# A change to a kernel

A Trainium2 kernel in Tile. Each change is traced through the code before it is run; then its result is given, and at the end why.

## The inputs

From the reference program:

~~~python
D_MODEL = 1024
BATCH = 1
SEQ = 256
DEPTH = 2
N_HEADS = 16
HEAD_DIM = 64
ATTN_DIM = N_HEADS * HEAD_DIM
ROT_DIM = HEAD_DIM // 4
ROPE_THETA = 500000.0
D_FF = 2816
FFN_RESIDUAL_WEIGHT = 0.5
N_A_LAYERS = DEPTH // 2
N_B_LAYERS = DEPTH - N_A_LAYERS
DILATION_PAIRS = ((128, 1), (512, 4), (2048, 16))
MOBA_BLOCK = 256
MOBA_TOPK = 3
MOBA_Q_CHUNK = 32
RMS_EPS = 1e-6
kernel_name = 'hybrid_dilated_moba_yoco'
_drawn_inputs = setup_inputs
def setup_inputs(seed: int = 0) -> dict:
    key = jax.random.key(seed)
    ks = jax.random.split(key, 18)
    f32 = jnp.float32
    def w(k, shape, fan_in):
        return jax.random.normal(k, shape, f32) * (fan_in ** -0.5)
    def gain(k, shape):
        return 1.0 + 0.02 * jax.random.normal(k, shape, f32)
    return {
        'x': jax.random.normal(ks[0], (BATCH, SEQ, D_MODEL), f32),
        'ffn1_norm': gain(ks[1], (DEPTH, D_MODEL)),
        'ffn1_w_gate': w(ks[2], (DEPTH, D_MODEL, D_FF), D_MODEL),
        'ffn1_w_up': w(ks[3], (DEPTH, D_MODEL, D_FF), D_MODEL),
        'ffn1_w_down': w(ks[4], (DEPTH, D_FF, D_MODEL), D_FF),
        'mix_norm': gain(ks[5], (DEPTH, D_MODEL)),
        'ffn2_norm': gain(ks[6], (DEPTH, D_MODEL)),
        'ffn2_w_gate': w(ks[7], (DEPTH, D_MODEL, D_FF), D_MODEL),
        'ffn2_w_up': w(ks[8], (DEPTH, D_MODEL, D_FF), D_MODEL),
        'ffn2_w_down': w(ks[9], (DEPTH, D_FF, D_MODEL), D_FF),
        'a_w_qkv': w(ks[10], (N_A_LAYERS, D_MODEL, 3 * ATTN_DIM), D_MODEL),
        'a_w_o': w(ks[11], (N_A_LAYERS, ATTN_DIM, D_MODEL), ATTN_DIM),
        'kv_norm': gain(ks[12], (D_MODEL,)),
        'kv_w': w(ks[13], (D_MODEL, 2 * ATTN_DIM), D_MODEL),
        'b_w_q': w(ks[14], (N_B_LAYERS, D_MODEL, ATTN_DIM), D_MODEL),
        'b_w_o': w(ks[15], (N_B_LAYERS, ATTN_DIM, D_MODEL), ATTN_DIM),
        'final_norm': gain(ks[16], (D_MODEL,)),
    }
def setup_inputs(seed=0):
    import zlib
    import numpy as np
    out = dict(_drawn_inputs(seed))
    spreads = {}
    factors = {'ffn1_norm': 4.464,
     'mix_norm': 6.527,
     'ffn2_norm': 5.076,
     'kv_norm': 8.0,
     'final_norm': 2.859}
    for name, (base, spread) in spreads.items():
        noise = np.random.default_rng([zlib.crc32(name.encode()), seed]).standard_normal(out[name].shape)
        drawn = base * np.exp(spread * noise) if base else spread * noise
        out[name] = __import__('jax').numpy.asarray(drawn.astype(out[name].dtype))
    for name, factor in factors.items():
        out[name] = (out[name] * factor).astype(out[name].dtype)
    return out
~~~

## The kernel

This version passes the check below. Parts that the changes do not touch are left out, as marked.

~~~python
from contextlib import ExitStack
import numpy as np
import concourse.bass as bass
import concourse.tile as tile
from concourse import mybir
from concourse.masks import make_identity
from concourse._compat import with_exitstack
F32 = mybir.dt.float32
F32R = mybir.dt.float32r
AF = mybir.ActivationFunctionType
ALU = mybir.AluOpType
P = 128
S = 256
NT = S // P
D = 1024
KD = D // P
F = 2816
KF = F // P
H = 16
DH = 64
HG = 4
NG = H // HG
ROT = 16
HALF = ROT // 2
Q = 32
LEAD = 4
EPS = 1e-6
SCALE = DH ** -0.5
BIG = 1e30
GAINS = [("ffn1_norm", 0), ("mix_norm", 0), ("ffn2_norm", 0), ("kv_norm", None),
         ("ffn1_norm", 1), ("mix_norm", 1), ("ffn2_norm", 1)]
LAST_O = ("o", H // 2 - 1)
GX = len(GAINS) * KD
HOMES = ("mk", "gf", "qk", "qk", "pT", "kx6", "kx4", "kx2", "kx0")
# ... lines 35 to 56 left out
def trunk(ctx: ExitStack, tc: tile.TileContext, a: dict, out: bass.AP):
    nc = tc.nc
    PS = bass.MemoryType.PSUM
    const = ctx.enter_context(tc.tile_pool(name="const", bufs=1))
    rawp = ctx.enter_context(tc.tile_pool(name="rawp", bufs=5))
    wp = ctx.enter_context(tc.tile_pool(name="wp", bufs=7))
    xp = ctx.enter_context(tc.tile_pool(name="xp", bufs=1))
    ap_ = ctx.enter_context(tc.tile_pool(name="ap", bufs=22))
    ep = ctx.enter_context(tc.tile_pool(name="ep", bufs=5))
    pp = ctx.enter_context(tc.tile_pool(name="pp", bufs=2))
    sp = ctx.enter_context(tc.tile_pool(name="sp", bufs=4))
    accp = ctx.enter_context(tc.tile_pool(name="accp", bufs=5, space=PS))
    trp = ctx.enter_context(tc.tile_pool(name="trp", bufs=3, space=PS))
    aside = ctx.enter_context(tc.tile_pool(name="aside", bufs=1, space=bass.MemoryType.DRAM))
    def atile(shape, dt=F32, name="a"):
        return ap_.tile(shape, dt, tag="a", name=name)
    def acc(name):
        return accp.tile([P, 512], F32, tag="acc", name=name)
    def flat(ap):
        return ap.rearrange("p c n -> p (c n)")
    def parts_of(hi, lo, src, scale=1.0, later=None):
        def rest():
            if isinstance(scale, float):
                return first, nc.vector.tensor_sub(lo, src, hi.bitcast(F32))
            return first, nc.vector.scalar_tensor_tensor(lo, src, scale, hi.bitcast(F32), op0=ALU.mult, op1=ALU.subtract)
        first = nc.scalar.activation(hi, src, AF.Copy, scale=scale)
        (later or (lambda call: call()))(rest)
    def etile(name, dt=F32):
        return ep.tile([P, S], dt, tag="e", name=name)
    def trt(name):
        return trp.tile([P, 512], F32, tag="tr", name=name)
    both = const.tile([P, GX + KD * S], F32, name="gains_hT")
    gT, hT = both[:, :GX], both[:, GX:].rearrange("p (k s) -> p k s", s=S)
    def load_x(engine, k, end):
        cols = slice(GX + k * S if k else 0, GX + end * S)
        engine.dma_start(both[:, cols], a["gains_xT"][:, cols])
    early = rawp.tile([P, 2, 2, 512], F32, tag="raw", name="raw_0")
# ... lines 94 to 101 left out
    mean = const.tile([P, 1], F32, name="mean")
    nc.vector.memset(mean, 1.0 / D)
    expo = const.tile([P, 1], F32, name="expo")
    nc.vector.memset(expo, -0.5)
    def table(func, after):
        scrap = sp.tile([P, 1], F32, tag="scrap", name="scrap")
        nc.scalar.activation(scrap, after, func, scale=0.0)
    table(AF.Silu, expo)
    ident = const.tile([P, P], F32, name="ident")
    make_identity(nc, ident)
    blocks_mean = const.tile([P, P], F32, name="blocks_mean")
    same = const.tile([P, Q], F32, name="same")
# ... lines 114 to 119 left out
    rot = const.tile([P, NT, 2, ROT], F32, name="rot")
    def load_mask(i):
        mask = xp.tile([P, 3 * P], F32, tag="mk", name=f"mask_{i}")
        nc.sync.dma_start(mask, a["masks"][i])
        return mask
    marks, loads = {}, []
    def queued(p):
        stack = ExitStack()
        for ins in marks.get(p, ()):
            stack.enter_context(tc.issue_after(ins.ins))
        return stack
    def unit(name, k, n, srcs, behind=()):
        raw = rawp.tile([P, k, n], F32, tag="raw", name=f"raw_{name}")
# ... lines 133 to 136 left out
        for j in range(0, k, 1024 // n):
            kk = min(1024 // n, k - j)
            wh = wp.tile([P, kk, n], F32R, tag="wh", name=f"wh_{name}_{j}")
            wl = wp.tile([P, kk, n], F32R, tag="wl", name=f"wl_{name}_{j}")
# ... lines 141 to 147 left out
    def rows(w, k0, k, c0, n):
        return w[k0 * P:(k0 + k) * P, c0:c0 + n].rearrange("(k p) n -> p k n", p=P)
    def product(accs, xh, xl, ws, first, last):
        for ac, (wh, wl) in zip(accs, ws):
            nc.tensor.matmul(ac, xh, wh, start=first, stop=False)
        for ac, (wh, wl) in zip(accs, ws):
            nc.tensor.matmul(ac, xh, wl, start=False, stop=False)
        for ac, (wh, wl) in zip(accs, ws):
            nc.tensor.matmul(ac, xl, wh, start=False, stop=last)
    def products_t(acs, wss, xs, first, last, between=None):
        for ac, ws in zip(acs, wss):
            for i, ((wh, wl), x) in enumerate(zip(ws, xs)):
                nc.tensor.matmul(ac, wh, flat(x), start=first and i == 0, stop=False)
            if between is not None:
                between()
                between = None
        for ac, ws in zip(acs, wss):
            for i, ((wh, wl), x) in enumerate(zip(ws, xs)):
                nc.tensor.matmul(ac[:, :S], wl, x[:, 0, :], start=False, stop=last and i == len(ws) - 1)
    twos = {}
    def gain(k, gi, name, tag="x"):
        if tag == "x":
            if k % 2 == 0:
                twos[name] = xp.tile([P, 2, 2, S], F32R, tag=f"xx{k // 2}", name=f"x_{name}_{k}")
            x = twos[name][:, k % 2]
        else:
            x = xp.tile([P, 2, S], F32R, tag=f"{tag}{k}", name=f"x_{name}_{k}")
        g = gT[:, gi * KD + k:gi * KD + k + 1]
        parts_of(x[:, 0, :], x[:, 1, :], hT[:, k, :], g)
        return x
    def by_token(xs):
        return [lambda k, t=t: tuple(xs[k][:, i, t * P:(t + 1) * P] for i in range(2)) for t in range(NT)]
    class Norm:
        def __init__(self, gi, name):
            self.gi, self.name, self.x, self.late, self.col, self.row = gi, name, [], [], None, None
        def block(self, k):
            self.scale(k)
            self.square(k)
        def scale(self, k):
            self.x.append(gain(k, self.gi, self.name))
        def square(self, k):
            if k % 2:
                self.two_squares(k - 1)
        def two_squares(self, k):
            sq = atile([P, 2, S], name=f"sq_{self.name}_{k}")
            nc.scalar.activation(sq, hT[:, k:k + 2, :], AF.Square)
            if k:
                nc.vector.tensor_add(self.two, self.two, sq)
            else:
                self.two = sq
            if k == KD - 2:
                self.ss = sp.tile([P, S], F32, tag="ss", name=f"ss_{self.name}", bufs=1)
                nc.vector.tensor_add(self.ss, self.two[:, 0], self.two[:, 1])
        def finish(self):
            ps = trt(f"col_{self.name}")
            for t in range(NT):
                nc.tensor.matmul(ps[:, t:t + 1], self.ss[:, t * P:(t + 1) * P], mean, start=True, stop=True)
            v = sp.tile([P, NT], F32, tag="var", name=f"v_{self.name}")
            marks[self.name] = [nc.vector.tensor_scalar_add(v, ps[:, :NT], EPS)]
            r = sp.tile([P, NT], F32, tag="rms", name=f"c_{self.name}")
            nc.gpsimd.tensor_tensor(r, v, expo.to_broadcast([P, NT]), op=ALU.pow)
            self.col = [r[:, t:t + 1] for t in range(NT)]
        def fold(self):
            turned = etile(f"t_{self.name}")
            nc.vector.transpose(turned, self.ss)
            self.part = sp.tile([P, S // Q], F32, tag="part", name=f"part_{self.name}")
            nc.vector.tensor_reduce(self.part, turned.rearrange("p (c j) -> p c j", j=Q), axis=mybir.AxisListType.X,
                                    op=ALU.add)
        def gather(self):
            ps = trt(f"row_{self.name}")[:, :S // Q]
            nc.tensor.matmul(ps, blocks_mean, self.part, start=True, stop=True)
            v = sp.tile([P, S // Q], F32, tag="vars", name=f"w_{self.name}")
            marks[self.name] = [nc.vector.tensor_scalar_add(v, ps, EPS)]
            self.root = sp.tile([P, S // Q], F32, tag="root", name=f"d_{self.name}")
            nc.gpsimd.tensor_tensor(self.root, v, expo.to_broadcast([P, S // Q]), op=ALU.pow)
        def total(self):
            def small(n):
                return sp.tile([P, S // Q], F32, tag="small", name=f"{n}_{self.name}", bufs=6)
            half, pair, quarter, all_, self.var = [small(n) for n in ("half", "pair", "quarter", "all", "w")]
            for to, of in ((0, 1), (1, 0)):
                nc.scalar.activation(half[to * DH:(to + 1) * DH], self.part[of * DH:(of + 1) * DH], AF.Copy)
            nc.vector.tensor_add(pair, self.part, half)
            for to in range(P // Q):
                of = to ^ 1
                nc.scalar.activation(quarter[to * Q:(to + 1) * Q], pair[of * Q:(of + 1) * Q], AF.Copy)
            nc.vector.tensor_add(all_, pair, quarter)
            marks[self.name] = [nc.vector.tensor_scalar(self.var, all_, 1.0 / D, EPS, op0=ALU.mult, op1=ALU.add)]
        def rooted(self):
            self.root = sp.tile([P, S // Q], F32, tag="root", name=f"d_{self.name}")
            nc.gpsimd.tensor_tensor(self.root, self.var, expo.to_broadcast([P, S // Q]), op=ALU.pow)
        def columns(self):
            r = sp.tile([P, NT], F32, tag="rms", name=f"c_{self.name}")
            for b in range(P // Q):
                own = slice(b * Q, (b + 1) * Q)
                nc.gpsimd.tensor_copy(r[own], self.root[own, b::P // Q])
            self.col = [r[:, t:t + 1] for t in range(NT)]
        def no_product(self):
            self.fold()
            self.total()
            self.rooted()
            self.columns()
        def halved(self):
            half = sp.tile([P, NT], F32, tag="half", name=f"h_{self.name}")
            for t in range(NT):
                nc.gpsimd.tensor_scalar(half[:, t:t + 1], self.col[t], 0.5, None, op0=ALU.mult)
            return [half[:, t:t + 1] for t in range(NT)]
        def spread(self):
            self.row = sp.tile([P, S], F32, tag="row", name=f"r_{self.name}", bufs=1)
            nc.vector.transpose(self.row.rearrange("p (c j) -> p c j", j=Q),
                                self.root.rearrange("p (c o) -> p c o", o=1).to_broadcast([P, S // Q, Q]))
        def xs(self):
            return by_token(self.x)
    class Agenda:
        def __init__(self):
            self.now, self.calls = 0.0, []
        def after(self, wait, call, *args):
            self.calls.append((self.now + wait, call, args))
            self.calls.sort(key=lambda c: c[0])
        def soon(self, call):
            self.after(0.7, call)
        def run_next(self):
            at, call, args = self.calls.pop(0)
            self.now = max(self.now, at)
            call(*args)
        def run(self, steps):
            for cost in steps:
                if cost is None:
                    self.run_next()
                    continue
                self.now += cost
                while self.calls and self.calls[0][0] <= self.now:
                    self.run_next()
    class Pieces:
        def __init__(self, specs, beside):
            self.specs, self.raws, self.parts, self.rest, self.behind = specs, [], [], [], None
            self.beside = list(beside)
        def load(self, u):
            while len(self.raws) <= min(u, len(self.specs) - 1):
                name, k, n, srcs = self.specs[len(self.raws)]
                raw = rawp.tile([P, k, n], F32, tag="raw", name=f"raw_{name}")
                for dst, src in srcs:
                    loads.append(nc.sync.dma_start(raw if dst is None else raw[:, :, dst], src))
                self.raws.append(raw)
                for call in self.beside[len(self.raws) - 1:len(self.raws)]:
                    call()
        def split(self, i):
            end = 2 * len(self.specs)
            while len(self.parts) <= min(i, end - 1):
                m = len(self.parts)
                u, j = divmod(m, 2)
                self.load(u + 2)
                name, k, n, _ = self.specs[u]
                k //= 2
                raw = self.raws[u][:, j * k:j * k + k]
                wh, wl = [wp.tile([P, k, n], F32R, tag=tag, name=f"{tag}_{name}_{j}") for tag in ("wh", "wl")]
                nc.scalar.activation(wh, raw, AF.Copy)
                self.parts.append([(wh[:, r, :], wl[:, r, :]) for r in range(k)])
                self.rest.append(lambda wl=wl, raw=raw, wh=wh: nc.vector.tensor_sub(wl, raw, wh.bitcast(F32)))
                with queued(self.behind):
                    while len(self.rest) > (m < end - 1):
                        self.rest.pop(0)()
        def __getitem__(self, i):
            return self.get(i)
        def get(self, i, lead=LEAD):
            self.split(i + lead)
            return self.parts[i]
    def joined(ac, name, s=None):
        s = etile(f"j_{name}") if s is None else s
        nc.scalar.activation(s, ac[:, S:], AF.Copy)
        nc.vector.tensor_add(s, ac[:, :S], s)
        return s
    def quarter_sums(x, hi, lo, name):
        q = atile([P, 4, P], name=f"q_{name}")
        x = x.rearrange("p a (t n) -> p (a t) n", n=P)
        nc.vector.tensor_sub(q[:, :2], x[:, 0::3], x[:, 1:2].to_broadcast([P, 2, P]))
        nc.vector.tensor_add(q[:, 2], q[:, 1], x[:, 0])
        nc.vector.tensor_sub(q[:, 3], x[:, 2], q[:, 2])
        rest = []
        parts_of(hi, lo, flat(q), later=rest.append)
        return rest
    def ffn_blocks(name, wg, wu, norm, first=None, beside=(), sums=None, queue=()):
        blocks, pairs, rest = [], {}, []
        def weights(f, n):
            j = 2 * f + 2 * (n == "u")
            return unit(f"{name}_{n}{f}", KD, S, [(None, rows(wu if n == "u" else wg, 0, KD, f * P, S))], queue[j:j + 2])
        def both(f, pair):
            acs = [acc(f"{name}_{n}{f}") for n in "gu"]
            cols = slice(f % 2 * P, (f % 2 + 1) * P)
            products_t(acs, [[(wh[:, cols], wl[:, cols]) for wh, wl in w] for w in pair], norm.x, True, True)
            return acs
        def four(f, pair):
            acs = [(trt if n == "u" and (i or f % 4) else acc)(f"{name}_{n}{f + i}") for n in "gu" for i in range(2)]
            cols = [slice(i * P, (i + 1) * P) for i in range(2)]
            products_t(acs, [[(wh[:, c], wl[:, c]) for wh, wl in w] for w in pair for c in cols], norm.x, True, True)
            return acs
        def close(f, gate, up, g=None, u=None):
            g = joined(gate, f"{name}_g{f}") if g is None else g
            nc.vector.tensor_mul(g, g, norm.row)
            nc.scalar.activation(g, g, AF.Silu)
            u = joined(up, f"{name}_u{f}") if u is None else u
            pair = f // 2
            if sums is not None and pair in sums:
                if f % 2 == 0:
                    pairs[pair] = atile([P, 2, S], name=f"act2_{name}_{f}")
                prod = pairs[pair][:, f % 2]
            else:
                prod = g
            nc.vector.tensor_mul(prod, g, u)
            x = atile([P, 2, S], F32R, name=f"act_{name}_{f}")
            parts_of(x[:, 0], x[:, 1], prod)
            while rest:
                rest.pop(0)()
            if prod is not g and f % 2:
                rest.extend(quarter_sums(pairs.pop(pair), *sums[pair], f"{name}_{f}"))
            blocks.append(x)
            latest.append(x)
        done = []
        def close_all():
            if done and norm.row is None:
                norm.spread()
                if norm.col is None:
                    norm.columns()
            for i, (f, *args) in enumerate(done[2:], 2):
                if len(args) == 2:
                    done[i] = early_joined(f, args)
            for args in done[:2]:
                close(*args)
            del done[:2]
        def early_joined(f, acs):
            return (f, *acs, *[joined(ac, f"{name}_{n}{f}", atile([P, 2, S], name=f"j_{name}_{n}{f}")[:, 0])
                               for n, ac in zip("gu", acs)])
        def opening():
            acs = [[(trt if 2 * i + j < 3 else acc)(f"{name}_{n}{i}") for j, n in enumerate("gu")] for i in range(4)]
            parts = []
            def split(raw, k, cols=slice(0, 512), by=2):
                wh, wl = parts[k]
                for i in range(0, 2, by):
                    nc.scalar.activation(wh[:, i:i + by, cols], raw[:, i:i + by, cols], AF.Copy)
                nc.vector.tensor_sub(wl[:, :, cols], raw[:, :, cols], wh[:, :, cols].bitcast(F32))
            def step(fs, *ks):
                sums = [(i, n) for i in fs for n in range(2)]
                wss = [[(wh[:, n, i * P:(i + 1) * P], wl[:, n, i * P:(i + 1) * P]) for wh, wl in parts[ks[0]:ks[-1] + 1]]
                       for i, n in sums]
                products_t([acs[i][n] for i, n in sums], wss, norm.x[ks[0]:ks[-1] + 1], ks[0] == 0, ks[-1] == KD - 1,
                           norm.gather if fs[0] == 3 else None)
            for k in range(KD):
                if k % 2 == 0:
                    raws = rawp.tile([P, 2, 2, 512], F32, tag="raw", name=f"raw_{k}") if k else early
                raw = raws[:, k % 2]
                parts.append([wp.tile([P, 2, 512], F32R, tag=tag, name=f"{tag}_0_{k}") for tag in ("wh", "wl")])
# ... lines 398 to 451 left out
    def left_sums(pairs, homes):
        sums, halves = {}, []
        assert len(pairs) <= len(homes)
        for i, home in zip(pairs, homes):
            if home in ("mk", "gf"):
                parts = xp.tile([P, 2, 512], F32R, tag=home, name=f"left_{i}")
                sums[i] = (parts[:, 0], parts[:, 1])
            elif home == "qk":
                if not halves:
                    both = ap_.tile([P, 2, 2, 512], F32R, tag=home, name=f"left_{i}", bufs=2)
                    halves += [both[:, 0], both[:, 1]]
                parts = halves.pop(0)
                sums[i] = (parts[:, 0], parts[:, 1])
            elif home == "pT":
                sums[i] = tuple(pp.tile([P, 512], F32R, tag=home, name=f"left_{i}_{j}") for j in range(2))
            else:
                sums[i] = tuple(xp.tile([P, 512], F32R, tag=f"{home[:2]}{int(home[2]) + j}", name=f"left_{i}_{j}")
                                for j in range(2))
        return sums
    latest = []
    class RightSums:
        def __init__(self, name, w, groups):
            self.kept, self.copies, self.moves = {}, [], []
            rows_of = w.rearrange("(i k p) (c n) -> k c p i n", k=2, p=P, n=512)
            for pairs in groups:
                m, step = len(pairs), max(pairs[-1] - pairs[0], 1)
                home = aside.tile([P, m, 4, 512], F32, tag=f"right_{name}{pairs[0]}", name=f"right_{name}{pairs[0]}")
                s00, s01, s10, s11 = [rows_of[k, c][:, pairs[0]:pairs[-1] + 1:step] for k in range(2) for c in range(2)]
                a, c, d, b = [home[:, :, j] for j in range(4)]
                self.copies += [(a, s00), (c, s11), (b, s11), (d, s10)]
                self.moves += [(a, s01), (c, s01), (b, a), (d, b)]
                self.kept.update({i: home[:, j] for j, i in enumerate(pairs)})
        def copy(self):
            if self.copies:
                with tc.issue_after(loads[-1].ins):
                    nc.sync.dma_start(*self.copies.pop(0))
        def add(self):
            if self.moves:
                to, of = self.moves.pop(0)
                nc.gpsimd.dma_start(to, of, accum_op=ALU.add)
        def paced(self):
            scrap = sp.tile([P, 1], F32, tag="scrap", name="scrap")
            mark = nc.gpsimd.tensor_copy(scrap, latest[-1][:, 0, 0:1].bitcast(F32))
            with tc.issue_after(mark.ins):
                self.add()
    class MadeSums:
        def __init__(self, name, w, pairs):
            home = aside.tile([P, len(pairs), 4, 512], F32, tag=f"made_{name}", name=f"made_{name}")
            self.w, self.name, self.todo, self.ready = w, name, list(enumerate(pairs)), []
            self.home, self.kept = home, {i: home[:, j] for j, i in enumerate(pairs)}
        def load(self):
            j, i = self.todo.pop(0)
            parts = [atile([P, 512], name=f"made_{self.name}{i}_{n}") for n in range(4)]
            with tc.issue_after(loads[-1].ins):
                for n, part in enumerate(parts):
                    k, c = divmod(n, 2)
                    nc.sync.dma_start(part, self.w[(2 * i + k) * P:(2 * i + k + 1) * P, c * 512:(c + 1) * 512])
            self.ready.append((j, parts))
        def make(self):
            j, (b11, b12, b21, b22) = self.ready.pop(0)
            nc.vector.tensor_add(b11, b11, b12)
            nc.vector.tensor_add(b12, b22, b12)
            nc.vector.tensor_add(b22, b11, b22)
            nc.vector.tensor_add(b21, b22, b21)
            for n, part in enumerate((b11, b12, b21, b22)):
                nc.gpsimd.dma_start(self.home[:, j, n], part)
    def made(sums, loads_at, makes_at):
        calls = {}
        for at in loads_at:
            calls.setdefault(at, []).append(sums.load)
        for at in makes_at:
            calls.setdefault(at, []).insert(0, sums.make)
        return {at: lambda run=run: [call() for call in run] for at, run in calls.items()}
    def spaced(copies, adds):
        calls = {}
        for at, sums in copies:
            calls.setdefault(at, []).append(sums.copy)
        for at, sums in adds:
            calls.setdefault(at, []).append(sums.paced)
        return {at: lambda run=run: [call() for call in run] for at, run in calls.items()}
    def together(*tables):
        calls = [dict(enumerate(t)) if not isinstance(t, dict) else t for t in tables]
        def run(f):
            for t in calls:
                if f in t:
                    t[f]()
        return [lambda f=f: run(f) for f in range(KF // 2)]
    def ffn(name, layer, which, norm, after, first=None, beside=(), homes=HOMES, fast=(), queue=(), kept={}, calls={}):
        wg, wu, wd = (a[f"ffn{which}_w_{n}"][layer] for n in ("gate", "up", "down"))
        sums = left_sums(fast, homes)
        blocks = ffn_blocks(name, wg, wu, norm, first, together(beside, calls), sums, queue)
        if which == 1:
            table(AF.Exp, blocks[-1][:, 0, 0:1].bitcast(F32))
        down(f"{name}_d", wd, blocks, sums, kept, norm.halved(), after)
    def quartered(name, w, acts, sums, kept, collected, tail=2):
        blocks = [[tuple(x[:, i, t * P:(t + 1) * P] for i in range(2)) for x in acts] for t in range(NT)]
        c11, c12, m1, m5, m7 = [acc(f"dn_{name}_{n}") for n in ("11", "12", "m1", "m5", "m7")]
        c21, m6, c22 = [trt(f"dn_{name}_{n}") for n in ("21", "m6", "22")]
        begun = set()
        def add(n, ac, x, ws, last=False):
            product([ac], *x, [ws], n not in begun, last)
            begun.add(n)
        def split(n, src):
            k = src.shape[1]
            wh, wl = [wp.tile([P, k, 512], F32R, tag=tag, name=f"{tag}_{name}_{n}") for tag in ("wh", "wl")]
            nc.scalar.activation(wh, src, AF.Copy)
            nc.vector.tensor_sub(wl, src, wh.bitcast(F32))
            return [(wh[:, i, :], wl[:, i, :]) for i in range(k)]
        def load(i):
            raw = rawp.tile([P, 4, 512], F32, tag="raw", name=f"raw_{name}_{i}")
            if i in kept:
                nc.sync.dma_start(raw[:, :2], rows(w, 2 * i, 2, 0, 512))
                nc.sync.dma_start(raw[:, 2], w[(2 * i + 1) * P:(2 * i + 2) * P, 512:])
                right = rawp.tile([P, 4, 512], F32, tag="raw", name=f"raw_{name}_{i}r")
                nc.sync.dma_start(right, kept[i])
                b11, b21 = split(f"{i}a", raw[:, :2])
                b22, = split(f"{i}b", raw[:, 2:3])
                ta, tc = split(f"{i}c", right[:, :2])
                td, tb = split(f"{i}d", right[:, 2:])
                return b11, b21, b22, ta, tc, tb, td
            nc.sync.dma_start(raw.rearrange("p (k c) n -> p k (c n)", k=2), rows(w, 2 * i, 2, 0, D))
            if i not in sums:
                return split(f"{i}a", raw[:, :2]) + split(f"{i}b", raw[:, 2:])
            n = 2 * (sorted(set(sums) - set(kept)).index(i) % 2)
            ac, bd = [xp.tile([P, 2, 512], F32, tag=f"xx{n + j}", name=f"sum_{name}_{i}{('ac', 'bd')[j]}") for j in range(2)]
            nc.vector.tensor_add(ac, raw[:, 0::3], raw[:, 1:2].to_broadcast([P, 2, 512]))
            nc.vector.tensor_add(bd[:, 0], ac[:, 0], raw[:, 3])
            nc.vector.tensor_add(bd[:, 1], bd[:, 0], raw[:, 2])
            b11, b21 = split(f"{i}a", raw[:, 0::2])
            b22, = split(f"{i}b", raw[:, 3:])
            ta, tc = split(f"{i}c", ac)
            tb, td = split(f"{i}d", bd)
            return b11, b21, b22, ta, tc, tb, td
        def fast(i, ws):
            b11, b21, b22, ta, tc, tb, td = ws
            l7, l5, l6, l3 = [tuple(v[:, j * P:(j + 1) * P] for v in sums[i]) for j in range(4)]
            x = [[blocks[t][2 * i + k] for k in range(2)] for t in range(NT)]
            last = i == max(sums)
            for n, ac, left, right in (("1", m1, x[0][0], b11), ("11", c11, x[0][1], b21), ("12", c12, l3, b22),
                                       ("5", m5, l5, ta), ("7", m7, l7, tc), ("6", m6, l6, tb),
                                       ("21", c21, x[1][1], td)):
                add(n, ac, left, right, last and len(n) == 1)
        def collect():
            a, b, c, d = [atile([P, 512], name=f"co_{name}_{n}") for n in "abcd"]
            nc.scalar.activation(a, m1, AF.Copy)
            nc.vector.tensor_sub(b, m6, a)
            nc.vector.tensor_sub(c, m7, b)
            nc.vector.tensor_sub(b, b, m5)
            nc.vector.scalar_tensor_tensor(d, m5, -1.0, c, op0=ALU.mult, op1=ALU.subtract)
            return [[a, b], [c, d]]
        quarters = [[("11", c11), ("12", c12)], [("21", c21), ("22", c22)]]
        pairs = KF // 2
        ahead, held = [load(0)], []
        for i in range(pairs):
# ... lines 606 to 608 left out
            if i in sums:
                fast(i, ws)
                if i == max(sums):
                    collected(collect())
            elif i < pairs - tail:
                for k in range(2):
                    for t in range(NT):
                        for c in range(2):
                            add(*quarters[t][c], blocks[t][2 * i + k], ws[2 * k + c])
            else:
                held += [(2 * i + k, ws[2 * k:2 * k + 2]) for k in range(2)]
        def close(t, c, cols=slice(0, 512), ac=None, between=None):
            n = quarters[t][c][0] if ac is None else "end"
            whole = quarters[t][c][1] if ac is None else ac
            to = whole[:, :cols.stop - cols.start]
            for j, (k, ws) in enumerate(held):
                add(n, to, blocks[t][k], tuple(v[:, cols] for v in ws[c]), k == KF - 1)
                if between is not None and j == len(held) - 2:
                    between()
            return whole
        return close
    def down(name, w, acts, sums, kept, cols, norm):
        outs = []
        def collected(shared):
            for t in range(NT):
                for part in shared[t]:
                    nc.scalar.activation(part, part, AF.Copy, scale=cols[t])
            outs.extend(shared)
        close = quartered(name, w, acts, sums, kept, collected)
        def turn(c, half):
            tr = trt(f"dt_{name}_{c}_{half}")
            for i in range(2):
                for t in range(NT):
                    at = i * S + t * P
                    nc.tensor.transpose(tr[:, at:at + P], outs[t][c][:, (2 * half + i) * P:(2 * half + i + 1) * P], ident)
            d = 4 * c + 2 * half
            h = hT[:, d:d + 2, :]
            nc.vector.tensor_add(h, tr.rearrange("p (k s) -> p k s", s=S), h)
            for i in range(2):
                norm.block(d + i)
        def turn_first():
            for half in range(2):
                turn(0, half)
        for c in range(2):
            for t in range(NT):
                ac = close(t, c, between=turn_first if (t, c) == (0, 1) else None)
                nc.vector.scalar_tensor_tensor(outs[t][c], ac, cols[t], outs[t][c], op0=ALU.mult, op1=ALU.add)
        norm.late += [lambda half=half: turn(1, half) for half in range(2)]
    def down_last(name, w, acts, sums, kept, h, cols, part, after):
        def collected(shared):
            for t in range(NT):
                for c in range(2):
                    nc.vector.scalar_tensor_tensor(h[t][c], shared[t][c], cols[t], h[t][c], op0=ALU.mult, op1=ALU.add)
        close = quartered(name, w, acts, sums, kept, collected)
        for t in range(NT):
            for c in range(2):
                n = 512 if (t, c) != (1, 1) else S
                ac = close(t, c, slice(0, n))
                nc.vector.scalar_tensor_tensor(h[t][c], ac, cols[t], h[t][c], op0=ALU.mult, op1=ALU.add)
                part(t, slice(c * 512, c * 512 + n))
            if t:
                end = close(1, 1, slice(S, 512), acc(f"dn_{name}_end")[:, :S])
                hc = h[1][1][:, S:]
                nc.vector.scalar_tensor_tensor(hc, end, cols[t], hc, op0=ALU.mult, op1=ALU.add)
                part(t, slice(512 + S, 1024), True)
            after(t)
    def out_t(name, pieces, base, blocks, norm, queue, tail=3):
        accs = [acc(f"ot_{name}_{i}") for i in range(KD // 2)]
        def step(i, k, ws):
            wh, wl = ws
            for j in range(2):
                d = slice((2 * i + j) * P, (2 * i + j + 1) * P)
                ac = accs[i][:, j * S:(j + 1) * S]
                hi, lo = blocks[k][:, 0, :], blocks[k][:, 1, :]
                nc.tensor.matmul(ac, wh[:, d], hi, start=k == 0 and j == 0, stop=False)
                nc.tensor.matmul(ac, wh[:, d], lo, start=False, stop=False)
                nc.tensor.matmul(ac, wl[:, d], hi, start=False, stop=k == KD - 1 and j == 1)
        for k in range(KD - tail):
            with queued(queue.get(k)):
                ws = pieces.get(base + k, 3)[0]
            while len(blocks) <= k:
                yield None
            for i in range(KD // 2):
                step(i, k, ws)
                yield 0.72
        held = [(k, pieces[base + k][0]) for k in range(KD - tail, KD)]
        while len(blocks) < KD:
            yield None
        for i in range(KD // 2):
# ... lines 698 to 705 left out
    def rotate(v, t, name):
        n = v.shape[1]
        cs = rot[:, t, 0:1, :].to_broadcast([P, n, ROT])
        sn = rot[:, t, 1:2, :].to_broadcast([P, n, ROT])
        ta = sp.tile([P, n, ROT], F32, tag="rota", name=f"ra_{name}", bufs=2)
        tb = sp.tile([P, n, ROT], F32, tag="rotb", name=f"rb_{name}", bufs=2)
        nc.vector.tensor_mul(ta, v[:, :, :ROT], cs)
        nc.vector.tensor_mul(tb[:, :, :HALF], v[:, :, HALF:ROT], sn[:, :, :HALF])
        nc.vector.tensor_mul(tb[:, :, HALF:], v[:, :, :HALF], sn[:, :, HALF:])
        nc.vector.tensor_add(v[:, :, :ROT], ta, tb)
    def attention(agenda, operands, mask, name, blocks, idle):
# ... lines 717 to 719 left out
        def scores(pairs):
            qk, _ = operands(pairs[0] // (HG // 2))
            heads = [(p, i) for p in pairs for i in range(2)]
            ps = [(acc if n > 2 else trt)(f"s_{name}{p}_{i}") for n, (p, i) in enumerate(heads)]
            for n, (q, k) in enumerate(((0, 0), (0, 1), (1, 0))):
                for to, (p, i) in zip(ps, heads):
                    b, own = p % (HG // 2), owns[i]
                    nc.tensor.matmul(to[:, segs[1]], qk[own, q, b, 1], qk[own, k, 2 + b].rearrange("p t n -> p (t n)"),
                                     start=n == 0, stop=n == 2)
            for to, (p, i) in zip(ps, heads):
# ... lines 730 to 735 left out
            for n, (to, (p, i)) in enumerate(zip(ps, heads)):
                nm = sp.tile([P, NT], F32, tag="nm", name=f"nm_{name}{p}_{i}", bufs=8)
                ls = sp.tile([P, NT], F32, tag="ls", name=f"ls_{name}{p}_{i}", bufs=8)
# ... lines 739 to 747 left out
        def soften(sm, nm, ls):
            for t, seg in enumerate(segs):
                nc.scalar.activation(sm[:, seg], sm[:, seg], AF.Exp, bias=nm[:, t:t + 1], scale=-1.0,
                                     accum_out=ls[:, t:t + 1])
            agenda.after(1.3, scale, sm, ls)
        def scale(sm, ls):
            nc.vector.reciprocal(ls, ls)
            for t, seg in enumerate(segs):
                done = nc.gpsimd.tensor_scalar(sm[:, seg], sm[:, seg], ls[:, t:t + 1], None, op0=ALU.mult)
            scaled.append(done)
            with tc.issue_after(done.ins):
                for call in idle.get(len(scaled), ()):
                    call()
        def turned(p, i, n):
            if n == 0:
                trs[p, i] = trt(f"pt_{name}{p}_{i}")
            nc.tensor.transpose(trs[p, i][:, n * P:(n + 1) * P], sms[p, i][:, n * P:(n + 1) * P], ident)
        def turn(p, i, begun=0):
            for n in range(begun, 3):
                turned(p, i, n)
            tr = trs[p, i][:, :3 * P]
            pT = pTs[p, i] = pp.tile([P, 2, 3 * P], F32R, tag="pT", name=f"pT_{name}{p}_{i}")
            hi = nc.scalar.activation(pT[:, 0], tr, AF.Copy)
            def rest():
                marks[p] = [hi, nc.vector.tensor_sub(pT[:, 1], tr, pT[:, 0].bitcast(F32))]
            agenda.soon(rest)
# ... lines 774 to 799 left out
        def values_on(p):
            values(p, True)
        def close(p, s, acs):
            for own, ac in zip(owns, acs):
                nc.vector.tensor_add(s[own], ac[:DH], s[own])
            x = atile([P, 2, S], F32R, name=f"oT_{name}{p}")
            def split():
                parts_of(x[:, 0], x[:, 1], s, later=lambda low: agenda.soon(lambda: marks.update({("o", p): low()})))
            agenda.soon(split)
            agenda.after(1.5, arrived, x)
        def arrived(x):
            blocks.append(x)
            if len(blocks) == KD:
                table(AF.Silu, x[:, 0, 0:1].bitcast(F32))
        return scores, turn, values, values_on
    def mixer(name, segs, plan, wo, mask, after, queue={}, beside=(), idle={}):
        n = HG * DH
        blocks, heads, qks, vss = [], {}, {}, {}
# ... lines 818 to 829 left out
        def column(norm):
            if norm is segs[0][0]:
                norm.finish()
            else:
                norm.no_product()
            pieces.behind = norm.name
# ... lines 836 to 840 left out
        scores, turn, values, values_on = attention(agenda, lambda g: (qks[g], vss.get(g)), mask, name, blocks, idle)
        def turns(p):
            for i in range(2):
                turn(p, i)
        def turn_in(g, t):
            if t == 0:
                qks[g] = ap_.tile([P, 2, 4, NT, P], F32R, tag="qk", name=f"qk_{name}{g}", bufs=2)
# ... lines 848 to 854 left out
            if t == NT - 1:
                for wait, step, p in plan[g]:
                    agenda.after(wait, {"s": scores, "t": turns, "v": values, "vt": values_on}[step], p)
        def evacuate(i, t, r, ac, parts):
            at, turned = 0, []
# ... lines 860 to 864 left out
            for kind, _, _, c, first in parts:
                for j in range(c // n):
# ... lines 867 to 874 left out
                    at += n
            for g in sorted(set(turned)):
                if ("q", g, t) in heads and ("k", g, t) in heads:
                    agenda.after(4.4 - 0.8 * t if i == 0 else 3.2, turn_in, g, t)
        def projections():
            for i, (norm, x, parts) in enumerate(segs):
                acs = [acc(f"{''.join(part[0] for part in parts)}_{name}{i}_{t}") for t in range(NT)]
                for k0 in range(0, KD, 4):
                    for t in range(NT):
# ... lines 884 to 887 left out
                        if k0 + 4 == KD:
                            agenda.after(0.6 if norm.col is None else 0.0,
                                         lambda t=t, i=i, norm=norm, ac=acs[t], parts=parts:
                                         evacuate(i, t, norm.col[t], ac, parts))
        agenda.run(projections())
        agenda.run(out_t(f"{name}o", pieces, base, blocks, after, queue))
    def first(k):
        if k % 2 == 0:
            load_x(nc.sync, k, k + 2 if k else 1)
        n0.scale(k)
    n0, n1, n2 = Norm(0, "n0"), Norm(1, "n1"), Norm(2, "n2")
    n3, n5, n6 = Norm(4, "n3"), Norm(5, "n5"), Norm(6, "n6")
    f10, f20, f11, f21 = [RightSums(name, w, groups) for name, w, groups in (
        ("f10_d", a["ffn1_w_down"][0], ((1, 3), (5, 7))),
        ("f20_d", a["ffn2_w_down"][0], ((2, 4), (6, 8))),
        ("f11_d", a["ffn1_w_down"][1], ((1, 3), (5, 7))),
        ("f21_d", a["ffn2_w_down"][1], ((1, 2), (4, 5), (7, 8))))]
    calls_f10 = spaced([(at, f10) for at in (2, 2, 3, 3, 4, 4, 5, 5)], [(at, f10) for at in (3, 4, 5, 6, 7, 8, 9, 9)])
    ffn("f10", 0, 1, n0, n1, first, fast=(1, 2, 3, 4, 5, 6, 7), kept=f10.kept, calls=calls_f10)
    nc.sync.dma_start(rot, a["rot"].rearrange("t p c n -> p t c n"))
    mask = load_mask(0)
    xs = n1.xs()
    w, n = a["a_w_qkv"][0], HG * DH
    qk = [(n1, xs, [("q", w, g * n, n, g), ("k", w, H * DH + g * n, n, g)]) for g in range(NG)]
    v = [(n1, xs, [("v", w, 2 * H * DH + g * n, 2 * n, g)]) for g in (0, 2)]
    def steps(g, first, *at):
        return [(first, "s", (2 * g, 2 * g + 1))] + [(wait, step, 2 * g + i)
                                                     for wait, step, i in zip(at, "tvtv", (0, 0, 1, 1))]
    def joined_steps(g, first, *at):
        return [(first, "s", (2 * g, 2 * g + 1))] + [(wait, step, 2 * g + i)
                                                     for wait, step, i in zip(at, ("t", "vt", "v"), (0, 0, 1))]
    def ending(at, apart=2.6):
        return [(at, "t", 4)] + [(at + apart * i + 2.1, "vt" if i < 3 else "v", 4 + i) for i in range(4)]
    mixer("a", [qk[0], v[0], qk[1], qk[2], qk[3], v[1]],
          [steps(0, 3.0, 11.0, 14.5, 16.5, 19.3), steps(1, 3.0, 11.0, 13.8, 16.5, 19.3), steps(2, 3.0),
           [(4.0, "s", (6, 7))] + ending(8.4)],
          a["a_w_o"][0], mask, n2, {3: 4, 4: 5}, beside=[lambda: None] * 2 + [f20.copy] * 12, idle={4: [f20.add] * 2, 8: [f20.add], 12: [f20.add], 16: [f20.add] * 3})
    calls_f20 = spaced([(at, f11) for at in range(4, 8)], [(1, f20)] + [(at, f11) for at in range(6, 10)])
    m20 = MadeSums("f20_d", a["ffn2_w_down"][0], (0, 3, 7))
    ffn("f20", 0, 2, n2, n3, fast=tuple(range(9)), queue=(6, 7) + (LAST_O,) * 6, kept=m20.kept | f20.kept,
        calls=calls_f20, beside=together(made(m20, (0, 1, 2), (1, 2, 3))))
    kx = []
    calls_f11 = spaced([(at, f11) for at in range(1, 5)], [(at, f11) for at in range(2, 10, 2)])
    ffn("f11", 1, 1, n3, n5, homes=HOMES[:5]+("qk","qk"), fast=(1, 2, 3, 4, 5, 6, 7),
        beside=[lambda k=k: kx.append(gain(k, 3, "kx", "kx")) for k in range(KD)], kept=f11.kept, calls=calls_f11)
    mask = load_mask(1)
    xkv, xq = by_token(kx), n5.xs()
    wq, wkv = a["b_w_q"][0], a["kv_w"]
    kv = [(n3, xkv, [("k", wkv, g * n, n, g), ("v", wkv, H * DH + g * n, n, g)]) for g in range(2)]
    q = [(n5, xq, [("q", wq, g * n, 2 * n, g)]) for g in (0, 2)]
    k2, v2 = [(n3, xkv, [(kind, wkv, c0 + 2 * n, 2 * n, 2)]) for kind, c0 in (("k", 0), ("v", H * DH))]
    mixer("b", [kv[0], q[0], kv[1], k2, q[1], v2],
          [joined_steps(0, 3.0, 11.0, 15.5, 19.8), joined_steps(1, 4.0, 12.4, 16.5, 20.7), [],
           steps(2, 2.2) + [(7.0, "s", (6, 7))] + ending(9.4, 2.7)],
          a["b_w_o"][0], mask, n6, {3: 4}, beside=[lambda: None] * 2 + [f21.copy] * 12, idle={4: [f21.add], 8: [f21.add] * 2, 16: [f21.add] * 3})
    gfin = xp.tile([P, D], F32, tag="gf", name="gfin")
    nc.sync.dma_start(gfin, a["final_norm"].rearrange("(o d) -> o d", o=1).to_broadcast([P, D]))
    calls_f21 = spaced([], [(at, f21) for at in range(1, 7)])
    sums = left_sums((1, 2, 3, 4, 5, 6, 7, 8), ("mk", "kx4", "kx6", "qk", "qk", "pT","qk","qk"))
    h = [[xp.tile([P, 512], F32, tag=f"kx{2 * t + c}", name=f"h_{t}_{c}") for c in range(2)] for t in range(NT)]
    def turn_h(t, c):
        tr = trt(f"h_{t}_{c}")
        for k in range(4):
            nc.tensor.transpose(tr[:, k * P:(k + 1) * P], hT[:, 4 * c + k, t * P:(t + 1) * P], ident)
        nc.scalar.activation(h[t][c], tr, AF.Copy)
    turns = [lambda t=t, c=c: turn_h(t, c) for t in range(NT) for c in range(2)]
    blocks = ffn_blocks("f21", a["ffn2_w_gate"][1], a["ffn2_w_up"][1], n6, beside=together([lambda: None] + turns, calls_f21), sums=sums,
                        queue=(4, 5, 6, 7) + (LAST_O,) * 4)
    parts = [[], []]
    outs = [[None, None] for t in range(NT)]
    def finish_part(t, cols, last=False):
        n = cols.stop - cols.start
        part = sp.tile([P, 1], F32, tag="ssqf", name=f"ssq_{t}_{cols.start}", bufs=5)
        junk = atile([P, 512], name=f"sq_{t}_{cols.start}")[:, :n]
        c, o = divmod(cols.start, 512)
        src = h[t][c][:, o:o + n]
        if last:
            nc.vector.tensor_tensor_reduce(junk, src, src, scale=1.0 / D, scalar=total(t), op0=ALU.mult, op1=ALU.add,
                                           accum_out=part)
            parts[t] = [part]
# ... lines 968 to 970 left out
        if o == 0:
            outs[t][c] = atile([P, 512], name=f"out_{t}_{c}")
        nc.vector.tensor_mul(outs[t][c][:, o:o + n], src, gfin[:, cols])
    def total(t):
        v = sp.tile([P, 1], F32, tag="varf", name=f"var_{t}")
        nc.gpsimd.tensor_scalar(v, parts[t][0], parts[t][1], EPS, op0=ALU.add, op1=ALU.add)
        for part in parts[t][2:]:
            nc.gpsimd.tensor_tensor(v, v, part, op=ALU.add)
        return v
    def finish(t):
        v = total(t) if len(parts[t]) > 1 else parts[t][0]
        r = sp.tile([P, 1], F32, tag="rmsf", name=f"rms_{t}")
        nc.gpsimd.tensor_tensor(r, v, expo, op=ALU.pow)
        if t == 0:
            for c in range(2):
                nc.scalar.activation(outs[t][c], outs[t][c], AF.Copy, scale=r)
                nc.sync.dma_start(out[0, :P, c * 512:(c + 1) * 512], outs[t][c])
            return
        first, own, rest, left = outs[t][1][:, :S], outs[t][0][:, :384], outs[t][1][:, S:], outs[t][0][:, 384:]
        nc.scalar.activation(own, own, AF.Copy, scale=r)
        for part in (first, left, rest):
            nc.vector.tensor_scalar_mul(part, part, r)
        for engine, part, c0 in ((nc.sync, first, 512), (nc.scalar, outs[t][0], 0), (nc.sync, rest, 512 + S)):
            engine.dma_start(out[0, t * P:(t + 1) * P, c0:c0 + part.shape[-1]], part)
    down_last("f21_d", a["ffn2_w_down"][1], blocks, sums, f21.kept, h, n6.halved(), finish_part, finish)
_INS = ["ffn1_w_gate", "ffn1_w_up", "ffn1_w_down", "ffn2_w_gate", "ffn2_w_up", "ffn2_w_down",
        "a_w_qkv", "a_w_o", "kv_w", "b_w_q", "b_w_o", "final_norm"]
def kernel(**inputs):
    import concourse.bacc as bacc
    from concourse.bass_utils import run_bass_kernel_spmd
    nc = bacc.Bacc("TRN2", target_bir_lowering=False, num_devices=1, dynamic_dma_scratch_size=1024)
    rot, masks = shape_constants()
    x = np.asarray(inputs["x"])[0]
    xT = x.T.reshape(KD, P, S).transpose(1, 0, 2)
    rows = [np.asarray(inputs[n] if layer is None else inputs[n][layer]) for n, layer in GAINS]
    gains = np.concatenate([g.reshape(KD, P) for g in rows]).T
    gains_xT = np.concatenate([gains, xT.reshape(P, KD * S)], axis=1)
    arrays, args = {}, {}
    for name, v in [(n, inputs[n]) for n in _INS] + [("gains_xT", gains_xT), ("rot", rot), ("masks", masks)]:
        v = np.ascontiguousarray(v)
        arrays[f"in_{name}_dram"] = v
        args[name] = nc.dram_tensor(f"in_{name}_dram", v.shape, mybir.dt.from_np(v.dtype), kind="ExternalInput").ap()
    out = nc.dram_tensor("out_0_dram", (1, S, D), F32, kind="ExternalOutput").ap()
    with tile.TileContext(nc) as tc:
        trunk(tc, args, out)
    r = run_bass_kernel_spmd(nc, [arrays], core_ids=[0])
    return r.results[0]["out_0_dram"]
~~~

## The check

Each version is built for the chip and then run in the instruction-level simulator with its race detector on. The run must end, and the outputs must be finite and agree with the reference within bounds. A version can fail by a data race, a semaphore race, a deadlock, NaN or inf, wrong values, a read of memory that it has not written, or a refusal by the build. The simulator fills memory that was never written with NaN and refuses most reads of bytes that still belong to an earlier tile. Tile gives a tile its slot at its first write; tiles of one tag take their slots in the order in which the code first writes them, while other ready work may be reordered; a deadlock over slots is found when the kernel is built.

## Change 1, to the kernel above

~~~diff
--- before.py
+++ after.py
@@ -572,7 +572,7 @@
             nc.sync.dma_start(raw.rearrange("p (k c) n -> p k (c n)", k=2), rows(w, 2 * i, 2, 0, D))
             if i not in sums:
                 return split(f"{i}a", raw[:, :2]) + split(f"{i}b", raw[:, 2:])
-            n = 2 * (sorted(set(sums) - set(kept)).index(i) % 2)
+            n = 2 * (sorted(set(sums) - set(kept)).index(i) % 2 if name != "f21_d" else 0)
             ac, bd = [xp.tile([P, 2, 512], F32, tag=f"xx{n + j}", name=f"sum_{name}_{i}{('ac', 'bd')[j]}") for j in range(2)]
             nc.vector.tensor_add(ac, raw[:, 0::3], raw[:, 1:2].to_broadcast([P, 2, 512]))
             nc.vector.tensor_add(bd[:, 0], ac[:, 0], raw[:, 3])
@@ -664,7 +664,7 @@
             for c in range(2):
                 n = 512 if (t, c) != (1, 1) else S
                 ac = close(t, c, slice(0, n))
-                nc.vector.scalar_tensor_tensor(h[t][c], ac, cols[t], h[t][c], op0=ALU.mult, op1=ALU.add)
+                nc.vector.scalar_tensor_tensor(h[t][c][:, :n], ac[:, :n], cols[t], h[t][c][:, :n], op0=ALU.mult, op1=ALU.add)
                 part(t, slice(c * 512, c * 512 + n))
             if t:
                 end = close(1, 1, slice(S, 512), acc(f"dn_{name}_end")[:, :S])
@@ -923,9 +923,7 @@
            [(4.0, "s", (6, 7))] + ending(8.4)],
           a["a_w_o"][0], mask, n2, {3: 4, 4: 5}, beside=[lambda: None] * 2 + [f20.copy] * 12, idle={4: [f20.add] * 2, 8: [f20.add], 12: [f20.add], 16: [f20.add] * 3})
     calls_f20 = spaced([(at, f11) for at in range(4, 8)], [(1, f20)] + [(at, f11) for at in range(6, 10)])
-    m20 = MadeSums("f20_d", a["ffn2_w_down"][0], (0, 3, 7))
-    ffn("f20", 0, 2, n2, n3, fast=tuple(range(9)), queue=(6, 7) + (LAST_O,) * 6, kept=m20.kept | f20.kept,
-        calls=calls_f20, beside=together(made(m20, (0, 1, 2), (1, 2, 3))))
+    ffn("f20", 0, 2, n2, n3, fast=(1, 2, 3, 4, 5, 6, 7, 8), queue=(6, 7) + (LAST_O,) * 6, kept=f20.kept, calls=calls_f20)
     kx = []
     calls_f11 = spaced([(at, f11) for at in range(1, 5)], [(at, f11) for at in range(2, 10, 2)])
     ffn("f11", 1, 1, n3, n5, homes=HOMES[:5]+("qk","qk"), fast=(1, 2, 3, 4, 5, 6, 7),
@@ -940,10 +938,9 @@
           [joined_steps(0, 3.0, 11.0, 15.5, 19.8), joined_steps(1, 4.0, 12.4, 16.5, 20.7), [],
            steps(2, 2.2) + [(7.0, "s", (6, 7))] + ending(9.4, 2.7)],
           a["b_w_o"][0], mask, n6, {3: 4}, beside=[lambda: None] * 2 + [f21.copy] * 12, idle={4: [f21.add], 8: [f21.add] * 2, 16: [f21.add] * 3})
-    gfin = xp.tile([P, D], F32, tag="gf", name="gfin")
-    nc.sync.dma_start(gfin, a["final_norm"].rearrange("(o d) -> o d", o=1).to_broadcast([P, D]))
+    m21 = MadeSums("f21_d", a["ffn2_w_down"][1], (0, 3))
     calls_f21 = spaced([], [(at, f21) for at in range(1, 7)])
-    sums = left_sums((1, 2, 3, 4, 5, 6, 7, 8), ("mk", "kx4", "kx6", "qk", "qk", "pT","qk","qk"))
+    sums = left_sums(range(9), ("mk", "kx4", "kx6", "qk", "qk", "pT", "qk", "qk", "gf"))
     h = [[xp.tile([P, 512], F32, tag=f"kx{2 * t + c}", name=f"h_{t}_{c}") for c in range(2)] for t in range(NT)]
     def turn_h(t, c):
         tr = trt(f"h_{t}_{c}")
@@ -951,7 +948,7 @@
             nc.tensor.transpose(tr[:, k * P:(k + 1) * P], hT[:, 4 * c + k, t * P:(t + 1) * P], ident)
         nc.scalar.activation(h[t][c], tr, AF.Copy)
     turns = [lambda t=t, c=c: turn_h(t, c) for t in range(NT) for c in range(2)]
-    blocks = ffn_blocks("f21", a["ffn2_w_gate"][1], a["ffn2_w_up"][1], n6, beside=together([lambda: None] + turns, calls_f21), sums=sums,
+    blocks = ffn_blocks("f21", a["ffn2_w_gate"][1], a["ffn2_w_up"][1], n6, beside=together([lambda: None] + turns, calls_f21, made(m21, (0, 1), (1, 2))), sums=sums,
                         queue=(4, 5, 6, 7) + (LAST_O,) * 4)
     parts = [[], []]
     outs = [[None, None] for t in range(NT)]
@@ -992,7 +989,9 @@
             nc.vector.tensor_scalar_mul(part, part, r)
         for engine, part, c0 in ((nc.sync, first, 512), (nc.scalar, outs[t][0], 0), (nc.sync, rest, 512 + S)):
             engine.dma_start(out[0, t * P:(t + 1) * P, c0:c0 + part.shape[-1]], part)
-    down_last("f21_d", a["ffn2_w_down"][1], blocks, sums, f21.kept, h, n6.halved(), finish_part, finish)
+    gfin = xp.tile([P, D], F32, tag="xx2", name="gfin")
+    nc.sync.dma_start(gfin, a["final_norm"].rearrange("(o d) -> o d", o=1).to_broadcast([P, D]))
+    down_last("f21_d", a["ffn2_w_down"][1], blocks, sums, m21.kept | f21.kept, h, n6.halved(), finish_part, finish)
 _INS = ["ffn1_w_gate", "ffn1_w_up", "ffn1_w_down", "ffn2_w_gate", "ffn2_w_up", "ffn2_w_down",
         "a_w_qkv", "a_w_o", "kv_w", "b_w_q", "b_w_o", "final_norm"]
 def kernel(**inputs):
~~~

### Trace

1. The diff in order.
   - `load` in `quartered`: for `"f21_d"`, n is fixed at 0, so the sum tiles use tags xx0 and xx1.
   - `down_last`: the add into h takes `[:, :n]` of h and of the PSUM bank.
   - f20: `MadeSums` is gone; fast is now pairs 1..8, kept is `f20.kept`, and there is no `beside`.
   - `gfin` leaves tag gf. `m21` for pairs (0, 3) is new, and `left_sums` takes range(9) with a ninth home, gf.
   - f21's `together` gains `made(m21, (0, 1), (1, 2))`.
   - `gfin` is made under tag xx2 after `ffn_blocks`, and kept becomes `m21.kept | f21.kept`.

2. The index in `load`. `f21.kept` covers 1, 2, 4, 5, 7, 8 from the groups ((1, 2), (4, 5), (7, 8)), and `m21` adds 0 and 3. Of range(9), only pair 6 remains, so index(6) is 0 and n is 0 whatever the new condition does. The `ac` and `bd` tiles take xx0 and xx1. For f20 the remainder is 1, 3, 5, 7, giving n = 0, 2, 0, 2, and every index exists. `name` is a parameter of `quartered`, and `"f21_d"` is the string that `down_last` passes.

3. Does the narrowed add lose a term? With pair 0 in sums, no pair before the tail takes the plain branch of f21. `fast` adds to m1, c11, c12, m5, m7, m6 and c21, never to c22. The first write of c22 is therefore `close(1, 1, slice(0, 256))`: "22" is not in `begun`, so the first matmul has start=True and covers columns 0..255.
   - Columns 256..511 of c22 are never written in this down projection. The old whole-bank add would have read them; `ac[:, :n]` with n = 256 does not.
   - The right half comes from `close(1, 1, slice(S, 512), acc(...)[:, :S])` under the name "end". It also starts fresh, and is added to `h[1][1][:, S:]`.
   - Every term of c22 is then counted: Strassen pairs 0..8 through `collected`, and held pairs 9 and 10 through `close`.
   - For the other three quarters n is 512, so the slice is the whole. c11, c12 and c21 were begun by `fast` over all 512 columns, so `close` accumulates onto set bits; the Trainium skill's page on PSUM says a matmul without the first flag adds where the bit is set.

4. Are the Strassen stop and start flags right from pair 0? At i = 0 all seven names are absent from `begun`, so all seven start. At i = 4 none does. At i = 8, `last` is true and the one-character names m1, m5, m7 and m6 stop, after which `collect` reads them. max(sums) is 8, below the held pairs 9 and 10.

5. f20 without pair 0 in sums. `load(0)` returns `split(...a) + split(...b)`: four weights in (k c) order, read as `ws[2 * k + c]`. It begins c11, c12, c21 and c22 over 512 columns; pairs 1..8 then go through `fast`. `left_sums` zips eight pairs with nine homes, and the assertion allows it; kx0 goes unused. `f20.kept` holds 2, 4, 6, 8. Its 8 moves are run by 2 + 1 + 1 + 3 in mixer a and one at f = 1, all eight, before the kept reads. `together((), calls_f20)` gives an empty dict for the first table, which is legal.

6. Do the made values match what the reader takes? `make` forms b11 = s00+s01 (a), b12 = s11+s01 (c), b22 = a+s11 (b), b21 = b+s10 (d), and writes the slots as a, c, d, b. The reader takes `ta, tc` from `right[:, :2]` and `td, tb` from `right[:, 2:]`: the same order. Both pairs are loaded (f = 0, 1) and made (f = 1, 2). At f = 1, `insert(0, ...)` puts make before load, so `ready` is not empty. The DRAM tile is written by gpsimd DMAs and read by `nc.sync.dma_start(right, kept[i])`. Tile places the wait on the DRAM tile, so queue order is not relied on.

7. Can the "a" slots (22 of 2 KiB) run out? At f = 1 one set of four parts may still be draining while the next four load, so 8 slots. If the index counts pairs (the call site is in left-out lines), acts number at most about six by f = 2, with act2 and q beside them: roughly 17. The mixer's eight oT tiles and the norm squares are released by work that is earlier in the code. Late in f21, after f = 17, there are 18 acts plus act2 and q: 20. The tail pairs use `prod = g` from ep, so the acts reach 22 once act2 and q are released. `collect` takes four after pairs 0..17 were consumed. No slot waits on a later instruction in the printed lines.

8. Tag gf for `left_8`. Shape [P, 2, 512] is 4096 B, the same as the old gfin. Its preceding owner is f11's second fast pair, read in f11's `fast`, long finished. The reader is `fast(8)`. With gfin no longer in gf, no live tile is displaced.
   - The other homes: mk for pair 0 waits for mask_1's readers in mixer b; kx4..kx7 serve pairs 1 and 2; h uses kx0..kx3. The four "qk" homes take two tiles of bufs=2, for pairs 3, 4 and 6, 7; pT takes two slots for pair 5. None overlaps.

9. `gfin` on xx2. [P, 1024] fp32 is 4096 B per partition, and the norm tile [P, 2, 2, 256] is also 4096 B, so the slot does not grow. The previous owner is n6's x for k = 4 and 5, read by the gate and up matmuls. The DMA comes after `ffn_blocks` in the code, so its wait is on matmuls whose weight loads precede it on the sync queue. Could it block those loads? They are earlier. The down loads behind it need nothing that gfin withholds.
   - Later users of xx2: `down_last` calls no `gain`, and pair 6's sums use xx0 and xx1, so no later tile waits for gfin's slot, which gfin holds until `finish_part` multiplies by it. `finish_part` and `total` are defined earlier, but `finish_part` is called inside `down_last`, after the name is bound.

10. Raw and weight slots for pair 0 kept: two of five raw slots, four wh and four wl of seven. With another pair ahead that is eight wh; the eighth waits for pair 0's matmuls, which depend on its own splits and on work that is earlier in the code. Lines 606 to 608, which hold the look-ahead, are left out. DVE operands in `make` are SBUF tiles of equal shape at partition 0, so they start in one quadrant.

11. Precision: the fast pairs move from nine plus eight to eight plus nine over f20 and f21; the products keep their hi/lo splits, so no new loss of scale arises.

12. Weighing: no fault was followed to a failure. The riskiest new access is the read of c22, whose right half is now unwritten; `ac[:, :n]` closes it. Next is gfin in xx2, closed by n = 0 for f21. Remaining doubt is slot pressure in left-out lines. The forecast is that the version passes.

Verdict before the run: it passes the check (chance of passing: 88 in 100).

### Result

The version passed the check. It also gave the right result on a Trainium2 chip.

## Why change 1 passed

A near version read memory that it had not written, or went out of bounds:

~~~text
RuntimeError: Attempt to read data for psum tensor dn_f21_d_22_10051 (id: 355) accessed memory that's potentially conflicting with
  - f21_u19_9806 (line 87, id: 343)
~~~

From that version to this one:

~~~diff
--- before.py
+++ after.py
@@ -665,5 +665,5 @@
                 n = 512 if (t, c) != (1, 1) else S
                 ac = close(t, c, slice(0, n))
-                nc.vector.scalar_tensor_tensor(h[t][c], ac, cols[t], h[t][c], op0=ALU.mult, op1=ALU.add)
+                nc.vector.scalar_tensor_tensor(h[t][c][:, :n], ac[:, :n], cols[t], h[t][c][:, :n], op0=ALU.mult, op1=ALU.add)
                 part(t, slice(c * 512, c * 512 + n))
             if t:
~~~

The place where this could most easily break is `c22`. With `left_sums(range(9), ...)` every pair before the two tail pairs goes to `fast(i, ws)`, which never adds to "22". Its first write is therefore `close(1, 1, ...)`, where `n = 512 if (t, c) != (1, 1) else S` gives 256 columns. Columns 256 to 511 are computed in a separate "end" bank.

The passing line reads only `ac[:, :n]` and writes `h[t][c][:, :n]`. The near version added the whole `ac`. Its message names `dn_f21_d_22`, conflicting with `f21_u19`. Both come from tag "tr" (`four` takes `trt` for that up block), so the unwritten half still belonged to the earlier tile. The stated check refuses such a read.

The kernel before the change also added the whole bank, but there pair 0 was outside `sums`. Its plain branch `add(*quarters[t][c], ...)` began `c22` over all 512 columns. On a chip the near version would likely add stale sums into the right half of `h[1][1]` (not run).

The trace in hindsight. The forecast was right, and step 3 decided it: it counted "22" as absent from `begun`, 256 columns written, and `ac[:, :n]` as the read that matches. The near message confirms its claim that the whole-bank add would have read the unwritten columns.

Step 7 is false in "after pairs 0..17 were consumed": `collect` runs after pairs 0 to 8, which are blocks 0 to 17. Its "roughly 17" slots is a guess that rests on left-out lines in `ffn_blocks`. Step 10 rests on the left-out look-ahead of `quartered`. Step 6 is right that `ready` is not empty at f = 1, but the reason is the load at f = 0, not that `insert(0, ...)` puts make before load.

The pass settles that slot pressure under "a" and the `gfin` move to xx2 build and run; the chip run gave the right result.

To carry over. When a change sends the last whole-bank contribution of a PSUM accumulator elsewhere, check which columns the remaining matmuls write, and that every read of that bank is cut to those columns.
